# A change to a kernel

A Trainium2 kernel in raw Bass. Each change is traced through the code before it is run; then its result is given, and at the end why.

## The inputs

From the reference program:

~~~python
D_MODEL = 1024
BATCH = 1
SEQ = 512
DEPTH = 2
CHUNK = 64
N_MIXERS = 2
FOX_HEADS = 8
FOX_HEAD_DIM = D_MODEL // FOX_HEADS
Q_BLOCK = 128
RET_HEADS = 4
RET_QK_DIM = D_MODEL // RET_HEADS
RET_V_DIM = 2 * D_MODEL // RET_HEADS
D_FF = -(-8 * D_MODEL // (3 * 256)) * 256
ROPE_BASE = 10000.0
EPS = 1e-6
N_FOX_LAYERS = (DEPTH + 1) // 2
N_RET_LAYERS = DEPTH // 2
N_NSA_LAYERS = (DEPTH + N_MIXERS - 1) // N_MIXERS
N_DIFF_LAYERS = DEPTH // N_MIXERS
REL_BUCKETS = 32
REL_MAX_DIST = 128
N_BIAS_MAPS = 16
NSA_HEADS = 16
NSA_GROUPS = 4
NSA_HPG = NSA_HEADS // NSA_GROUPS
NSA_HEAD_DIM = D_MODEL // NSA_HEADS
NSA_WIDTH = NSA_HEADS * NSA_HEAD_DIM
NSA_KV = NSA_GROUPS * NSA_HEAD_DIM
CMP_BLOCK = 32
CMP_STRIDE = 16
CMP_HIDDEN = 2 * NSA_HEAD_DIM
SEL_BLOCK = 64
SEL_TOPK = 8
WINDOW = 512
NSA_QBLOCK = 64
NSA_SPLIT_SIZES = [NSA_WIDTH] + [NSA_KV] * 6 + [3 * NSA_HEADS, NSA_WIDTH]
NSA_IN = sum(NSA_SPLIT_SIZES)
DIFF_HEADS = 8
DIFF_HALF = D_MODEL // (2 * DIFF_HEADS)
def setup_inputs(seed=0):
    out = dict(first_inputs(seed))
    for name, value in second_inputs(seed + 1).items():
        if name != "x":
            out[name + "_2"] = value
    return out
def setup_inputs(seed=0):
    import zlib
    import numpy as np
    out = dict(_drawn_inputs(seed))
    spreads = {}
    factors = {}
    for name, (base, spread) in spreads.items():
        noise = np.random.default_rng([zlib.crc32(name.encode()), seed]).standard_normal(out[name].shape)
        drawn = base * np.exp(spread * noise) if base else spread * noise
        out[name] = __import__('jax').numpy.asarray(drawn.astype(out[name].dtype))
    for name, factor in factors.items():
        out[name] = (out[name] * factor).astype(out[name].dtype)
    return out
~~~

## The kernel

This version passes the check below. Parts that the changes do not touch are left out, as marked.

~~~python
import math
from contextlib import ExitStack
import numpy as np
import concourse.bass as bass
from concourse import mybir
F32 = mybir.dt.float32
F32R = mybir.dt.float32r
ACT = mybir.ActivationFunctionType
ALU = mybir.AluOpType
AX = mybir.AxisListType
S = 512
D = 1024
# ... lines 13 to 18 left out
RAW_SLOTS, HL_SLOTS = 4, 5
# ... lines 20 to 52 left out
def weight_chunks():
    chunks = []
    def block8(name, *cols):
        nk = 1024 // sum(n for _, n in cols)
        for r0 in range(0, D, nk * 128):
            chunks.append((name, r0, nk, cols))
# ... lines 59 to 102 left out
CHUNKS = weight_chunks()
class Tally:
# ... lines 105 to 113 left out
    def up(self, name, *keys, step=1):
        v = self.count.get(name, 0) + step
        self.count[name] = v
        for key in keys:
            self.value[name, key] = v
        self.newest[name.split("_")[0]] = (name, v)
        return self.sem(name), step
    def at(self, name, key):
        if self.counting:
            return self.sem(name), 0
        return self.sem(name), self.value[name, key]
# ... lines 125 to 140 left out
    def wait_ge(self, sem, value):
        if value and self.met.get(id(sem), 0) < value:
            self.met[id(sem)] = value
            self.do.wait_ge(sem, value)
# ... lines 145 to 148 left out
    for engine in ("pe", "act", "dve", "pool"):
# ... lines 150 to 152 left out
def memory(nc, ctx, I, C, out, scratch, kept):
    M = Memory()
    M.I, M.C, M.scratch = I, C, scratch
    M.kept = kept.rearrange("(t p) n -> p t n", p=128)
    M.x_rows = I["x"][0].rearrange("(t p) n -> p t n", p=128)
    M.out_rows = out[0].rearrange("(t p) n -> p t n", p=128)
    M.W = {
        "fox": I["fox_w_in"][0], "foxo": I["fox_w_out"][0], "ret": I["ret_w_in"][0], "reto": I["ret_w_out"][0],
        "ffi0": I["ffn_w_in"][0], "ffi1": I["ffn_w_in"][1], "ffo0": I["ffn_w_out"][0], "ffo1": I["ffn_w_out"][1],
        "nsa": I["nsa_w_in_2"][0], "nsao": I["nsa_w_out_2"][0], "diff": I["diff_w_in_2"][0], "diffo": I["diff_w_out_2"][0],
    }
    n = [0]
    def sb(stack, name, shape, dt=F32):
        n[0] += 1
        return stack.enter_context(nc.sbuf_tensor(f"{name}_{n[0]}", shape, dt))
    M.bank = [ctx.enter_context(nc.psum_tensor(f"bank{i}", [128, 512], F32)) for i in range(8)]
    with ExitStack() as stack:
        late_keys, late_values = sb(stack, "klx", [128, 4, S], F32R), sb(stack, "vcmp", [128, 4, 4, 64])
    M.X = sb(ctx, "x", [128, 4, D])
    M.HTh, M.HTl = sb(ctx, "hTh", [128, 8, S], F32R), sb(ctx, "hTl", [128, 8, S], F32R)
    M.ident = sb(ctx, "ident", [128, 128])
    M.xn = [sb(ctx, "xn", [128, D]) for _ in range(2)]
    M.raw = [sb(ctx, "raw", [128, 1024]) for _ in range(RAW_SLOTS)]
    M.hl = [(sb(ctx, "wh", [128, 1024], F32R), sb(ctx, "wl", [128, 1024], F32R)) for _ in range(HL_SLOTS)]
    M.smalls = sb(ctx, "smalls", [128, CELLS, 4])
    M.spare = [M.xn[k // 2][:, k % 2 * S:k % 2 * S + S] for k in range(4)]
    def norm_rows(stack):
        return sb(stack, "gain", [128, D]), sb(stack, "junk", [128, 512]), sb(stack, "cells", [128, 4, 8])
    M.norm = {}
# ... lines 182 to 199 left out
        M.ffn = [ffn()]
# ... lines 201 to 217 left out
    with ExitStack() as hold:
        a = M.nsa = Memory()
        a.Q0 = sb(hold, "qn", [128, 8, S], F32R)
        with ExitStack() as stack:
# ... lines 222 to 227 left out
            a.BT = [sb(stack, "bt", [128, 896]) for _ in range(2)]
# ... lines 229 to 259 left out
def chunk_views(M, n):
    _, _, nk, cols = CHUNKS[n]
    width = sum(k for _, k in cols)
# ... lines 263 to 269 left out
def turned(norm):
    def ready(k, t):
        for tt in (range(4) if t is None else (t,)):
            yield "act_ht", (norm, tt, k // 4)
            yield "dve_ht", (norm, tt, k // 4)
    return ready
def sp_program(sp, T, M):
    at, up = T.at, T.up
    def load_x(t):
        sp.do.dma_start(M.X[:, t, :], M.x_rows[:, t, :]).then_inc(*up(f"x{t}", "x", step=16))
    def load_weights(n):
        name, r0, nk, cols = CHUNKS[n]
        width = sum(k for _, k in cols)
# ... lines 283 to 287 left out
        for c0, k in cols:
# ... lines 289 to 313 left out
    at, up, I = T.at, T.up, M.I
# ... lines 315 to 331 left out
    at, up, f = T.at, T.up, M.fox
# ... lines 333 to 347 left out
    at, up, b = T.at, T.up, M.bias
# ... lines 349 to 356 left out
    at, up, r = T.at, T.up, M.ret
# ... lines 358 to 371 left out
                    *up("pool_rope", (w, n + 1), ("pair", c)))
                c += 1
    T.note("pool", "ret attention")
    T.note("pool", "ret gates")
    T.note("pool", "ret")
def pool_nsa(pool, T, M):
    at, up, a, I = T.at, T.up, M.nsa, M.I
    T.note("pool", "ffn1")
    T.note("pool", "nsa heads")
    stage_begins(pool, T, "ffn1")
    pool.do.dma_start(a.any[:, :], M.C["c_any"]).then_inc(*up("ldany", "any", step=16))
    pool.do.dma_start(M.kept, M.X[:, :, :]).then_inc(*up("stx", "kept", step=16))
    def load_bt(h):
        src = bass.AP(tensor=M.scratch.tensor, offset=M.scratch.offset + h * 1024, ap=[[1, 128], [1, 896]])
        pool.wait_ge(*at("ldscr", "scratch"))
        if h >= 2:
            pool.wait_ge(*at("act_exp", ("nsa", h - 2, 1, 3)))
        pool.do.dma_start(a.BT[h % 2][:, :], src).then_inc(*up(f"bt{h % 2}", h, step=16))
    def load_w1(n):
        src = I[f"nsa_cmp_w1_{n}_2"][0].rearrange("(t p) n -> p t n", p=128)
        for c in range(2):
            pool.do.dma_start(M.xn[c][:, :].rearrange("p (t n) -> p t n", t=8), src[:, 8 * c:8 * c + 8, :]).then_inc(
                *up(f"ldw1{n}", "w1", step=16))
    load_bt(0)
    for w in range(2):
        pool.do.memset(a.kvc[w][64:128, 0:4, 511:512], 0.0).then_inc(*up("pool_pad", (w, 0)))
        pool.wait_ge(*at("pool_pad", (w, 0)))
        pool.do.memset(a.kvc[w][:, 4, :], 0.0).then_inc(*up("pool_pad", (w, 1)))
        pool.wait_ge(*at("pool_pad", (w, 1)))
    for w, n in enumerate("kv"):
        pool.do.dma_start(a.per[:, w, :], I[f"nsa_cmp_pe_{n}_2"][0]).then_inc(*up("ldpe", "pe", step=16))
    for w, n in enumerate("kv"):
        for c in range(2):
            pool.do.dma_start(a.w2[:, w, c * 64:c * 64 + 64], I[f"nsa_cmp_w2_{n}_2"][0]).then_inc(*up("ldw2", "w2", step=16))
    pool.wait_ge(*at("stx", "kept"))
    pool.do.memset(a.vcmp[:, :, :, :], 0.0).then_inc(*up("pool_pad", "values"))
    pool.wait_ge(*at("pe_turned", ("n4", 2, 1)))
    pool.wait_ge(*at("pe_turned", ("n4", 3, 1)))
    load_w1("k")
    pool.wait_ge(*at("pe_cmp", ("hidden", 0)))
    load_w1("v")
    def weigh(n):
        h, br, i = n // 8, n // 4 % 2, n % 4
        buf, cell = a.rows[n % 6][:, 0:128 * (i + 1)], M.smalls[:, n % CELLS, 2:3]
        pool.wait_ge(*at("dve_gate", "any"))
        pool.wait_ge(*at("dve_recip", ("nsa", n)))
        pool.do.tensor_scalar(buf, buf, cell, a.gate[:, i, 3 * h + 1 + br:3 * h + 2 + br], ALU.mult, ALU.mult).then_inc(
            *up("pool_weigh", n))
# ... lines 420 to 432 stand in the diff
            pool.wait_ge(*at("pool_cmp", (h, "gate")))
            pool.do.tensor_tensor(x[:, :, 0:31], x[:, :, 0:31], y[:, :, 2:3].to_broadcast([128, 4, 31]), ALU.mult).then_inc(
                *up("pool_cmp", (h, "weighed")))
    def after(n):
        h, br, i = n // 8, n // 4 % 2, n % 4
        if br == 1 and i == 3 and h % 2:
            t = h // 2
            oh, ol = attended(M, t)
            pool.wait_ge(*at("act_o", t))
            pool.do.tensor_tensor(ol, a.prod[:, :], oh.bitcast(F32), ALU.subtract).then_inc(*up("pool_o", t))
    for n in range(128 + 6):
        if n < 128:
            scores(n)
        if 0 <= n - 1 < 128:
            weigh(n - 1)
        if 0 <= n - 6 < 128:
            after(n - 6)
    T.note("pool", "nsa attention")
def pool_residual(pool, T, M):
    stage_begins(pool, T, "nsa attention")
    for t in range(4):
        pool.do.dma_start(M.X[:, t, :], M.kept[:, t, :]).then_inc(*T.up(f"ldx{t}", "back", step=16))
def pool_diff(pool, T, M):
    at, up, d, I = T.at, T.up, M.diff, M.I
    T.note("pool", "nsa")
    stage_begins(pool, T, "nsa")
    for n, m in enumerate(("q1", "k1", "q2", "k2")):
        pool.do.dma_start(d.lq[:, n, :], I[f"diff_lambda_{m}_2"][0].partition_broadcast(128)).then_inc(*up("ldlq", "lq", step=16))
    pool.do.dma_start(d.subr[:, :], I["diff_subln_2"][0].rearrange("(t p) -> t p", p=128)).then_inc(*up("ldsub", "row", step=16))
    def load_bt(h):
        for m in range(2):
            k = 2 * h + m
            src = bass.AP(tensor=M.scratch.tensor, offset=M.scratch.offset + k * 1024 + 384, ap=[[1, 128], [1, 512]])
            if h >= 2:
                pool.wait_ge(*at("act_exp", ("diff", 4 * (h - 2) + 3, m)))
            pool.do.dma_start(d.BT[k % 4][:, :], src).then_inc(*up(f"btd{k % 4}", k, step=16))
    def weigh(n):
        i = n % 4
        b0, r0 = d.rows[n % 6][:, 0:128 * (i + 1)], M.smalls[:, 2 * n % CELLS, 2:3]
        r1 = M.smalls[:, (2 * n + 1) % CELLS, 2:3]
        if i < 3:
            pool.wait_ge(*at("dve_recip", ("diff", n, 0)))
            pool.do.tensor_scalar(b0, b0, r0, None, ALU.mult).then_inc(*up("pool_weigh", ("diff", n, 0)))
        pool.wait_ge(*at("dve_recip", ("diff", n, 1)))
        pool.wait_ge(*at("dve_lam", "lambda"))
        pool.do.tensor_scalar(r1, r1, d.lam[:, 4:5], None, ALU.mult).then_inc(*up("pool_weigh", ("diff", n, 1)))
    for n in range(32 + 1):
        if n == 0:
            load_bt(0)
        if n < 32 and n % 4 == 1 and n // 4 + 1 < 8:
            load_bt(n // 4 + 1)
        if n >= 1:
            weigh(n - 1)
    T.note("pool", "diff")
def halves(M):
    return lambda k: (M.HTh[:, k, :], M.HTl[:, k, :])
def pe_bank(pe, T, b):
    for name, key in pe.free[b]:
        pe.wait_ge(*T.at(name, key))
def pe_weights(pe, T, n):
    pe.wait_ge(*T.at("act_hi", n))
    pe.wait_ge(*T.at("dve_lo", n))
def pe_product(pe, T, M, tag, mode, rows, operand, ready, width, freed, late=None):
    banks = T.bank[tag] = pe.banks4()
    n_out = max(1, width // 128) if mode == "F" else 4
    if late:
        pe_late(pe, T, M, late)
    k0 = 0
    while k0 < rows:
        n = pe.use
        pe.use += 1
        wh, wl, nk = chunk_views(M, n)
        first, last = k0 == 0, k0 + nk == rows
        for o in range(n_out):
            b = banks[o]
            if first:
                pe_bank(pe, T, b)
            pe_weights(pe, T, n)
            for k in range(nk):
                for name, key in ready(k0 + k, None if mode == "F" else o):
                    pe.wait_ge(*T.at(name, key))
                h, l = operand(k0 + k)
                if mode == "F":
                    f1 = min(width, o * 128 + 128)
                    x, y = wh[:, k, o * 128:f1], wl[:, k, o * 128:f1]
                    dst, parts = M.bank[b][0:f1 - o * 128, :], [(x, h), (x, l), (y, h)]
                else:
                    dst, cols = M.bank[b][:, 0:width], slice(o * 128, o * 128 + 128)
                    parts = [(h[:, cols], wh[:, k, :]), (h[:, cols], wl[:, k, :]), (l[:, cols], wh[:, k, :])]
                for q, (x, y) in enumerate(parts):
                    stop = last and k == nk - 1 and q == 2
                    done = k == nk - 1 and q == 2 and o == n_out - 1
                    i = pe.do.matmul(dst, x, y, start=first and k == 0 and q == 0, stop=stop)
                    if stop or done:
                        i.then_inc(*T.up("pe_product", *[(tag, o)] * stop, *[("chunk", n)] * done))
# ... lines 528 to 534 stand in the diff
    pe.use += 4
    for o in range(4):
        c, cols = 0, slice(o * 128, o * 128 + 128)
        for tag, bs in zip(tags, banks):
            pe_bank(pe, T, bs[o])
            k0, each = 0, 4 // len(tags)
            for cc in range(each):
                n, wh, wl, nk = chunks[c]
                if c == 3 and late:
                    for t in late[1].get(o, ()):
# ... lines 545 to 554 stand in the diff
                                         stop=cc == each - 1 and end)
                        if end:
                            i.then_inc(*T.up("pe_product", *[(tag, o)] * (cc == each - 1), *[("chunk", n)] * (o == 3)))
                k0 += nk
                c += 1
        for tag, bs in zip(tags, banks):
            pe.free[bs[o]] = freed(tag, o)
        if closes:
            norm, lag = closes
            if o >= lag:
                pe_turn(pe, T, M, norm, o - lag)
def pe_by_half(pe, T, M, tag, ready, freed, late):
    banks = T.bank[tag] = pe.banks4()
    chunks = [(pe.use + c, *chunk_views(M, pe.use + c)) for c in range(2)]
    pe.use += 2
    for o in range(2):
        pe_bank(pe, T, banks[o])
    for half in range(2):
        cols = slice(half * 256, half * 256 + 256)
        for c, (n, wh, wl, nk) in enumerate(chunks):
            pe_weights(pe, T, n)
            for o in range(2):
                f = slice(o * 128, o * 128 + 128)
                for k in range(nk):
                    kk = c * nk + k
                    for t in (2 * half, 2 * half + 1):
                        for name, key in ready(kk, t):
                            pe.wait_ge(*T.at(name, key))
                    h, l = M.HTh[:, kk, cols], M.HTl[:, kk, cols]
                    for q, (x, y) in enumerate([(wh, h), (wh, l), (wl, h)]):
                        end = k == nk - 1 and q == 2
                        i = pe.do.matmul(M.bank[banks[o]][:, cols], x[:, k, f], y, start=half == 0 and kk == 0 and q == 0,
                                         stop=half == 1 and c == 1 and end, skip_group_check=True)
                        if end:
                            i.then_inc(*T.up("pe_product", *[(tag, o)] * (half == 1 and c == 1),
                                             *[("chunk", n)] * (half == 1 and o == 1)))
                if half == 1 and c == 1:
                    pe.free[banks[o]] = freed(o)
        if half == 0:
            pe_late(pe, T, M, late)
def pe_late(pe, T, M, late):
    norm, tiles = late
    for some in tiles.values():
        for t in some:
            pe_turn(pe, T, M, norm, t)
def pe_turn(pe, T, M, norm, t):
    b = M.xn[t % 2]
    for half in range(2):
# ... lines 603 to 623 left out
def pe_fox(pe, T, M):
    at, up, f, h_ = T.at, T.up, M.fox, halves(M)
    ready = turned("n0")
    pe.flip ^= 1
    pe_by_tile(pe, T, M, ["fox v0"], h_, ready, lambda tag, o: [("dve_out", (tag, o))], late=("n0", {1: (2,), 2: (3,)}))
    pe_product(pe, T, M, "fox f", "F", 8, h_, ready, 8, dve_frees("dve_f", "fox f"))
    pe_product(pe, T, M, "fox q0", "F", 8, h_, ready, 512, dve_frees("act_out", "fox q0"))
    pe_product(pe, T, M, "fox k0", "F", 8, h_, ready, 512, dve_frees("dve_out", "fox k0"))
    pe_product(pe, T, M, "fox q4", "F", 8, h_, ready, 512, dve_frees("act_out", "fox q4"))
    pe_product(pe, T, M, "fox k4", "F", 8, h_, ready, 512, dve_frees("dve_out", "fox k4"))
    pe_product(pe, T, M, "fox v1", "T", 8, h_, ready, 512, dve_frees("dve_out", "fox v1"))
# ... lines 635 to 682 left out
    pe_by_tile(pe, T, M, ["fox out1"], h_, o_ready, lambda tag, o: [("dve_x", (tag, o))], closes=("n1", 1))
    T.note("pe", "fox")
def pe_ffn(pe, T, M, i, late, closes):
    at, up, f, ready, h_ = T.at, T.up, M.ffn[i], turned(late[0]), halves(M)
    def gate(g):
        n, a, b = FFG[g][1], f"gate{i}{g}", f"up{i}{g}"
        if g == 0:
            pe_by_half(pe, T, M, a, ready, dve_frees("act_silu", a), late)
        else:
            pe_product(pe, T, M, a, "F", 8, h_, ready, n, dve_frees("act_silu", a))
        pe_product(pe, T, M, b, "F", 8, h_, ready, n, dve_frees("dve_up", b))
    def down(g):
        def operand(k):
# ... lines 696 to 699 left out
        if g == 5:
            pe_by_tile(pe, T, M, tags, operand, a_ready, lambda tag, o: [("dve_x", (tag, o))], closes=closes)
            return
        for tag in tags:
            pe_product(pe, T, M, tag, "T", FFG[g][1] // 128, operand, a_ready, 512, dve_frees("dve_x", tag))
# ... lines 705 to 720 left out
def pe_ret(pe, T, M):
    at, up, r, h_ = T.at, T.up, M.ret, halves(M)
    ready = turned("n2")
    pe.flip ^= 1
    pe_by_tile(pe, T, M, ["ret v0"], h_, ready, lambda tag, o: [("act_out", (tag, o))], late=("n2", {2: (3,)}))
    for half in range(2):
        for w in range(2):
            pe_product(pe, T, M, f"ret qk{half}{w}", "F", 8, h_, ready, 512,
                       lambda o: [("dve_rope", (w, half * 4 + o, "sin")), ("dve_rope", (w, half * 4 + o, "cos"))])
        pe_product(pe, T, M, f"ret v{1 + half}", "T", 8, h_, ready, 512, dve_frees("act_out", f"ret v{1 + half}"))
    pe_product(pe, T, M, "ret v3", "T", 8, h_, ready, 512, dve_frees("act_out", "ret v3"))
# ... lines 732 to 759 left out
    for h in range(4):
        pe_product(pe, T, M, f"ret g{h}", "T", 8, h_, ready, 512, dve_frees("act_silu", f"ret g{h}"))
# ... lines 762 to 773 left out
    def out_group(g):
        base = g % 2 * 4
        def operand(k):
# ... lines 777 to 780 left out
        if g == 3:
            pe_by_tile(pe, T, M, tags, operand, y_ready, lambda tag, o: [("dve_x", (tag, o))], closes=("n3", 1))
            return
        for tag in tags:
            pe_product(pe, T, M, tag, "T", 4, operand, y_ready, 512, dve_frees("dve_x", tag))
# ... lines 786 to 791 left out
def pe_nsa(pe, T, M):
    at, up, a, h_ = T.at, T.up, M.nsa, halves(M)
    ready = turned("n4")
    pe_by_tile(pe, T, M, ["nsa v"], h_, ready, lambda tag, o: [("dve_out", (tag, o))], late=("n4", {1: (2,), 2: (3,)}))
    pe_product(pe, T, M, "nsa c", "F", 8, h_, ready, 512, lambda o: [("act_kvc", o), ("dve_kvc", o)])
# ... lines 797 to 800 left out
        i = pe.do.transpose(M.bank[b][0:64, w * 32:w * 32 + 32], a.per[:, w, :], M.ident[0:32, 0:32])
    i.then_inc(*up("pe_cmp", "positions"))
    pe.free[b] = [("dve_pe", 1)]
    pe_product(pe, T, M, "nsa sw", "F", 8, h_, ready, 512, lambda o: [("act_k", o), ("dve_k", o)])
    def hidden(w):
        b = T.bank["nsa hidden", w] = pe.banks4()[0]
        pe_bank(pe, T, b)
        pe.wait_ge(*at(f"ldw1{'kv'[w]}", "w1"))
        pe.wait_ge(*at("dve_pe", 1))
        for o in (2 * w, 2 * w + 1):
            pe.wait_ge(*at("act_kvc", o))
            pe.wait_ge(*at("dve_kvc", o))
        pe.wait_ge(*at("pool_pad", (1, 1)))
        for t in range(16):
            i = pe.do.matmul(M.bank[b][:, 0:155].rearrange("p (g c) -> p g c", g=5),
                             M.xn[t // 8][:, t % 8 * 128:t % 8 * 128 + 128], a.kvc[w][:, :, 2 * t:2 * t + 481:16],
                             start=t == 0, stop=t == 15)
        i.then_inc(*up("pe_cmp", ("hidden", w)))
        pe.free[b] = [("act_hid", w)]
    hidden(0)
    pe_product(pe, T, M, "nsa gate", "F", 8, h_, ready, 48, dve_frees("act_gate", "nsa gate"))
    pe_product(pe, T, M, "nsa z0", "F", 8, h_, ready, 512, dve_frees("act_z", "nsa z0"))
    hidden(1)
    b = T.bank["nsa gates"] = pe.banks4()[0]
    pe_bank(pe, T, b)
    pe.wait_ge(*at("act_gate", ("nsa gate", 0)))
    for t in range(4):
        i = pe.do.transpose(M.bank[b][:, t * 48:t * 48 + 48], a.gtf[:, t * 128:t * 128 + 128], M.ident[0:48, 0:48])
    i.then_inc(*up("pe_cmp", "gates"))
    pe.free[b] = [("dve_gate", "copy")]
    b = T.bank["nsa keys"] = pe.banks4()[0]
    pe_bank(pe, T, b)
    for w in range(2):
        pe.wait_ge(*at("act_hid", w))
    pe.wait_ge(*at("ldw2", "w2"))
    pe.do.matmul(M.bank[b][:, 0:124], a.w2[:, 0, :], a.hid[:, 0, :], start=True, stop=True).then_inc(*up("pe_cmp", "keys"))
    pe.free[b] = [("act_kcmp", "hi"), ("dve_kcmp", "lo")]
    b = T.bank["nsa values"] = pe.banks4()[0]
    pe_bank(pe, T, b)
    for g in range(4):
        i = pe.do.matmul(M.bank[b][0:31, g * 64:g * 64 + 64], a.hid[:, 1, g * 31:g * 31 + 31], a.w2[:, 1, 0:64],
                         start=True, stop=True)
    i.then_inc(*up("pe_cmp", "values"))
    pe.free[b] = [("dve_vcmp", "values")]
    pe_product(pe, T, M, "nsa z4", "F", 8, h_, ready, 512, dve_frees("act_z", "nsa z4"))
    for base in (0, 4):
        pe_product(pe, T, M, f"nsa q{base}", "F", 8, h_, ready, 512,
                   lambda o: [("act_qhi", base + o), ("dve_qlo", base + o)])
# ... lines 849 to 856 stand in the diff
            qs = slice(i * 128, i * 128 + 128)
            pe.do.matmul(M.bank[3][:, qs], query(M, h)[:, qs], a.kcmp[:, :, :], start=True, stop=False)
            t = pe.do.matmul(M.bank[3][:, qs], query(M, h)[:, qs], a.kcml[:, :, :], start=False, stop=True)
        t.then_inc(*up("pe_cmp", ("scores", h)))
        pe.free[3] = [("dve_cmp", (h, "biased"))]
# ... lines 862 to 870 stand in the diff
        pe.do.matmul(M.bank[b][:, 0:L], query(M, h)[:, qs], a.k[br][:, g, 0:L], start=True, stop=False)
        pe.do.matmul(M.bank[b][:, 0:L], query(M, h)[:, qs], a.kl[br][:, g, 0:L], start=False, stop=True).then_inc(
            *up("pe_score", ("nsa", n)))
        pe.free[b] = [("dve_max", ("nsa", n))]
    def turn(n):
        h, br, i = n // 8, n // 4 % 2, n % 4
        b, buf = 4 + n % 2, a.rows[n % 6]
        pe_bank(pe, T, b)
        pe.wait_ge(*at("pool_weigh", n))
        for k in range(i + 1):
# ... lines 881 to 887 stand in the diff
                *up("pe_cmp", ("turned", h)))
            pe.free[3] = [("act_pc", h)]
    def after(n):
        h, br, i = n // 8, n // 4 % 2, n % 4
        g, par, t = h // 4, h % 2, h // 2
        rows, b = slice(64 * par, 64 * par + 64), 6 + t % 2
        if br == 0 and i == 0:
            pe_bank(pe, T, b)
            pe.wait_ge(*at("dve_out", ("nsa v", 3)))
        pe.wait_ge(*at("dve_pt" if i == 3 else "act_pt", ("nsa", n)))
        for j in range(i + 1):
            m = pe.do.matmul(M.bank[b][rows, i * 128:i * 128 + 128], a.V[:, j, br * 256 + g * 64:br * 256 + g * 64 + 64],
                             a.pT[n % 6][:, j, :], start=br == 0 and i == 0 and j == 0, stop=False, skip_group_check=True)
        m.then_inc(*up("pe_pv", ("nsa", n)))
        if br == 1 and i == 3:
            pe.wait_ge(*at("act_pc", h))
            pe.wait_ge(*at("dve_vcmp", "values"))
            for k in range(4):
                m = pe.do.matmul(M.bank[b][rows, k * 128:k * 128 + 128], a.vcmp[:, k, g, :], a.pcT[:, :], start=False, stop=k == 3,
                                 skip_group_check=True)
            m.then_inc(*up("pe_pv", ("nsa head", h)))
            if par == 1:
                pe.free[b] = [("dve_o", t)]
    for p in range(0, 128 + 6, 2):
        for n in (p, p + 1):
            if n < 128:
                scores(n)
        for n in (p - 4, p - 3):
            if 0 <= n < 128:
                turn(n)
        if p >= 8 and p % 4 == 0:
            for n in range(p - 8, p - 4):
                after(n)
    T.note("pe", "nsa attention")
    def o_operand(k):
        return attended(M, k)
    def o_ready(k, t):
        return [("act_o", k), ("pool_o", k)]
    pe_product(pe, T, M, "post0 0", "T", 8, o_operand, o_ready, 512, lambda o: [("act_sum", ("post0", o, 0)), ("dve_y", ("post0", o, 0))])
    pe_by_tile(pe, T, M, ["post0 1"], o_operand, o_ready, lambda tag, o: [("act_sum", ("post0", o, 1)), ("dve_y", ("post0", o, 1))],
               closes=("n5", 2))
    T.note("pe", "nsa")
def pe_diff(pe, T, M):
    at, up, d, h_ = T.at, T.up, M.diff, halves(M)
    ready = turned("n5")
    pe.flip ^= 1
    pe_by_tile(pe, T, M, ["diff v0"], h_, ready, lambda tag, o: [("dve_out", (tag, o))], late=("n5", {1: (2,), 2: (3,)}))
    pe_product(pe, T, M, "diff v1", "T", 8, h_, ready, 512, dve_frees("dve_out", "diff v1"))
# ... lines 936 to 940 left out
    for base in (0, 4):
        pe_product(pe, T, M, f"diff z{base}", "F", 8, h_, ready, 512, dve_frees("act_z", f"diff z{base}"))
    for base in (0, 4):
        pe_product(pe, T, M, f"diff q{base}", "F", 8, h_, ready, 512, dve_frees("act_out", f"diff q{base}"))
        pe_product(pe, T, M, f"diff k{base}", "F", 8, h_, ready, 512, dve_frees("dve_out", f"diff k{base}"))
# ... lines 946 to 997 left out
    pe_by_tile(pe, T, M, ["post1 1"], h_, o_ready, lambda tag, o: [("act_sum", ("post1", o, 1)), ("dve_y", ("post1", o, 1))])
def act_split(act, T, M):
# ... lines 1000 to 1003 left out
    _, _, nk, cols = CHUNKS[n]
    m = nk * sum(k for _, k in cols)
# ... lines 1006 to 1013 left out
def act_product(act, T, M, chunks, n_out=0, take=None):
# ... lines 1015 to 1019 left out
def act_by_tile(act, T, M, take=None, late=None):
    for o in range(4):
        if late:
            for t in late[1].get(o, ()):
                act_turn(act, T, M, late[0], t)
# ... lines 1025 to 1032 left out
def act_squares(act, T, M, norm, t, half, src, name, key):
# ... lines 1034 to 1036 left out
    act.wait_ge(*T.at(name, key))
# ... lines 1038 to 1083 left out
def act_fox(act, T, M):
    at, up, f = T.at, T.up, M.fox
    act_by_tile(act, T, M, late=("n0", {1: (2,), 2: (3,)}))
# ... lines 1087 to 1137 left out
def act_ffn(act, T, M, i, late):
    at, up, f = T.at, T.up, M.ffn[i]
# ... lines 1140 to 1156 left out
    for t in late[1]:
        act_turn(act, T, M, late[0], t)
# ... lines 1159 to 1197 left out
def act_ret(act, T, M):
    at, up, r = T.at, T.up, M.ret
# ... lines 1200 to 1207 left out
    act_by_tile(act, T, M, take_v(0), late=("n2", {2: (3,)}))
# ... lines 1209 to 1256 left out
def act_nsa(act, T, M):
    at, up, a = T.at, T.up, M.nsa
    bank = T.bank
    act_by_tile(act, T, M, late=("n4", {1: (2,), 2: (3,)}))
# ... lines 1261 to 1270 left out
            own = slice(64 * g2, 64 * g2 + 64)
            act.do.activation(dst[own, 2 * (o % 2) + g2, :], M.bank[bank["nsa sw"][o]][own, :], ACT.Copy).then_inc(
                *up("act_k", (o, g2), o))
    def take_z(base):
        def take(o):
            act.wait_ge(*at("pe_product", (f"nsa z{base}", o)))
            if base:
                act.wait_ge(*at("dve_pe", 1))
                act.wait_ge(*at("pe_cmp", "values"))
                act.wait_ge(*at("pe_cmp", "gates"))
            act.do.activation(a.Z[:, base + o, :], M.bank[bank[f"nsa z{base}"][o]][:, :], ACT.Silu).then_inc(*up("act_z", (f"nsa z{base}", o)))
        return take
    def take_gate(o):
        act.wait_ge(*at("pe_product", ("nsa gate", 0)))
        act.do.activation(a.gtf, M.bank[bank["nsa gate"][0]][0:48, :], ACT.Sigmoid).then_inc(*up("act_gate", ("nsa gate", 0)))
    def hidden(w):
        act.wait_ge(*at("pe_cmp", ("hidden", w)))
        act.wait_ge(*at("dve_pev", w))
        act.do.activation(a.hid[:, w, :], M.bank[bank["nsa hidden", w]][:, 0:124], ACT.Silu, bias=a.pev[:, w:w + 1]).then_inc(*up("act_hid", w))
    def take_q(base):
        def take(o):
            t, b = base + o, o % 2
            r = 64 * (t // 2 % 2)
            hi = M.xn[0][:, b * S:b * S + S]
            act.wait_ge(*at("pe_product", (f"nsa q{base}", o)))
            act.wait_ge(*at("pe_cmp", ("hidden", 1)))
            if t >= 2:
                act.wait_ge(*at("act_q", t - 2))
                act.wait_ge(*at("dve_q", t - 2))
                act.wait_ge(*at("dve_qlo", t - 2))
            act.do.activation(hi.bitcast(F32R), M.bank[bank[f"nsa q{base}"][o]][:, :], ACT.Copy, scale=0.125).then_inc(*up("act_qhi", t))
            act.wait_ge(*at("act_qhi", t))
            for par in range(2):
                act.do.activation(query(M, 2 * t + par)[r:r + 64, :], hi[64 * par:64 * par + 64, :], ACT.Copy).then_inc(*up("act_q", t))
        return take
    act_product(act, T, M, 4, 4, take_c)
    act_product(act, T, M, 4, 4, take_sw)
    hidden(0)
    act_product(act, T, M, 1, 1, take_gate)
    act_product(act, T, M, 4, 4, take_z(0))
    hidden(1)
    act.wait_ge(*at("pe_cmp", "keys"))
    act.do.activation(a.kcmp[:, :, 0:31], M.bank[bank["nsa keys"]][:, 0:124].rearrange("p (g c) -> p g c", g=4), ACT.Copy).then_inc(
        *up("act_kcmp", "hi"))
    act_product(act, T, M, 4, 4, take_z(4))
    act_product(act, T, M, 4, 4, take_q(0))
    act_product(act, T, M, 4, 4, take_q(4))
    T.note("act", "nsa heads")
# ... lines 1319 to 1325 stand in the diff
        act.wait_ge(*at("dve_max", ("nsa", n)))
        act.do.activation(buf, buf, ACT.Exp, bias=mx, scale=-1.0, accum_out=sm).then_inc(*up("act_exp", ("nsa", n), ("nsa", h, br, i)))
    def turned_out(n):
        h, br, i = n // 8, n // 4 % 2, n % 4
        if i < 3:
            act.wait_ge(*at("pe_pt", ("nsa", n)))
            if n >= 6:
# ... lines 1333 to 1339 stand in the diff
            act.do.activation(a.pcT[:, :], M.bank[3][:, 0:128], ACT.Copy).then_inc(*up("act_pc", h))
    def after(n):
        h, br, i = n // 8, n // 4 % 2, n % 4
        if br == 1 and i == 3 and h % 2:
            act.wait_ge(*at("dve_o", h // 2))
            act.do.activation(attended(M, h // 2)[0], a.prod[:, :], ACT.Copy).then_inc(*up("act_o", h // 2))
    for n in range(128 + 6):
        if n < 128:
            exp(n)
        if 0 <= n - 4 < 128:
            turned_out(n - 4)
        if 0 <= n - 6 < 128:
            after(n - 6)
    T.note("act", "nsa attention")
    stage_begins(act, T, "nsa attention")
    def take_post(half):
        banks = T.bank[f"post0 {half}"]
        def take(o):
            act_squares(act, T, M, "post0", o, half, M.bank[banks[o]][:, :], "pe_product", (f"post0 {half}", o))
            if half:
                act_between(act, T, M, "post0", "n5", o)
        return take
    act_product(act, T, M, 4, 4, take_post(0))
    act_by_tile(act, T, M, take_post(1))
    T.note("act", "nsa")
def act_diff(act, T, M):
    at, up, d = T.at, T.up, M.diff
    bank = T.bank
    act_by_tile(act, T, M, late=("n5", {1: (2,), 2: (3,)}))
    act_product(act, T, M, 4)
    stage_begins(act, T, "nsa")
    act.wait_ge(*at("dve_lam", "dots"))
    act.do.activation(d.lam[:, 2:4], d.lam[:, 0:2], ACT.Exp).then_inc(*up("act_lam", "exp"))
    def take_z(base):
        def take(o):
            act.wait_ge(*at("pe_product", (f"diff z{base}", o)))
            act.do.activation(d.Z[:, base + o, :], M.bank[bank[f"diff z{base}"][o]][:, :], ACT.Silu).then_inc(*up("act_z", (f"diff z{base}", o)))
        return take
    def take_q(base):
        def take(o):
            act.wait_ge(*at("pe_product", (f"diff q{base}", o)))
            act.do.activation(d.qT[:, base + o, :], M.bank[bank[f"diff q{base}"][o]][:, :], ACT.Copy, scale=0.125).then_inc(
                *up("act_out", (f"diff q{base}", o)))
        return take
    for base in (0, 4):
        act_product(act, T, M, 4, 4, take_z(base))
    for base in (0, 4):
        act_product(act, T, M, 4, 4, take_q(base))
# ... lines 1388 to 1436 left out
def dve_split(dve, T, M):
# ... lines 1438 to 1441 left out
    _, _, nk, cols = CHUNKS[n]
    m = nk * sum(k for _, k in cols)
    wh, wl = M.hl[n % HL_SLOTS]
    dve.wait_ge(*T.at("act_hi", n))
    dve.do.tensor_tensor(wl[:, 0:m], M.raw[n % RAW_SLOTS][:, 0:m], wh[:, 0:m].bitcast(F32), ALU.subtract).then_inc(*T.up("dve_lo", n))
# ... lines 1447 to 1450 left out
def dve_product(dve, T, M, chunks, n_out=0, take=None):
# ... lines 1452 to 1456 left out
def dve_by_tile(dve, T, M, take=None, late=None):
    for o in range(4):
        if late:
            for t in late[1].get(o, ()):
                dve_turn(dve, T, M, late[0], t)
# ... lines 1462 to 1547 left out
def dve_fox(dve, T, M):
    at, up, f = T.at, T.up, M.fox
# ... lines 1550 to 1572 left out
    dve_by_tile(dve, T, M, take_v(0), late=("n0", {1: (2,), 2: (3,)}))
# ... lines 1574 to 1639 left out
def dve_ffn(dve, T, M, i, late):
    at, up, f = T.at, T.up, M.ffn[i]
# ... lines 1642 to 1655 left out
    for t in late[1]:
        dve_turn(dve, T, M, late[0], t)
# ... lines 1658 to 1712 left out
def dve_ret(dve, T, M):
    at, up, r = T.at, T.up, M.ret
# ... lines 1715 to 1732 left out
    dve_by_tile(dve, T, M, late=("n2", {2: (3,)}))
# ... lines 1734 to 1749 left out
    def normalise(h, i):
        m = h * 4 + i
        mean, var, (v, y, a, o, nm) = r.mv[:, m, 0:1], r.mv[:, m, 1:2], (r.cell[:, c, m:m + 1] for c in range(5))
        key = (h, i)
        dve.wait_ge(*at("pe_pv", ("ret", h, i)))
        dve.do.bn_stats(r.bst[:, m, :], M.bank[4 + i][:, :]).then_inc(*up("dve_ycell", (key, "stats")))
        dve.wait_ge(*at("dve_ycell", (key, "stats")))
        dve.do.bn_aggr(r.mv[:, m, :], r.bst[:, m, :]).then_inc(*up("dve_ycell", (key, "mean")))
        dve.wait_ge(*at("dve_ycell", (key, "mean")))
        dve.do.tensor_scalar(v, var, 1.0, EPS, ALU.mult, ALU.add).then_inc(*up("dve_ycell", (h, i, "v")))
        dve.wait_ge(*at("act_yroot", (h, i)))
        dve.do.reciprocal(y, a).then_inc(*up("dve_ycell", (key, "y")))
        dve.wait_ge(*at("dve_ycell", (key, "y")))
        dve.do.tensor_tensor(a, y, y, ALU.mult).then_inc(*up("dve_ycell", (key, "yy")))
        dve.wait_ge(*at("dve_ycell", (key, "yy")))
        dve.do.scalar_tensor_tensor(out=a, in0=a, scalar=-0.5, in1=v, op0=ALU.mult, op1=ALU.mult).then_inc(*up("dve_ycell", (key, "half")))
        dve.wait_ge(*at("dve_ycell", (key, "half")))
        dve.do.scalar_tensor_tensor(out=o, in0=a, scalar=1.5, in1=y, op0=ALU.add, op1=ALU.mult).then_inc(*up("dve_ycell", (key, "o")))
        dve.wait_ge(*at("dve_ycell", (key, "o")))
# ... lines 1769 to 1805 left out
def dve_nsa(dve, T, M):
    at, up, a, bank = T.at, T.up, M.nsa, T.bank
# ... lines 1808 to 1830 left out
    def take_q(base):
        def take(o):
            t, b = base + o, o % 2
            r = 64 * (t // 2 % 2)
            hi, lo = (x[:, b * S:b * S + S] for x in M.xn)
            dve.wait_ge(*at("act_qhi", t))
            if t >= 2:
                dve.wait_ge(*at("dve_q", t - 2))
            dve.do.scalar_tensor_tensor(out=lo, in0=M.bank[bank[f"nsa q{base}"][o]][:, :], scalar=0.125, in1=hi, op0=ALU.mult,
                                        op1=ALU.subtract).then_inc(*up("dve_qlo", t))
            dve.wait_ge(*at("dve_qlo", t))
            for par in range(2):
                dve.do.tensor_copy(query(M, 2 * t + par)[64 - r:128 - r, :], lo[64 * par:64 * par + 64, :]).then_inc(*up("dve_q", t))
        return take
    dve_by_tile(dve, T, M, take_v, late=("n4", {1: (2,), 2: (3,)}))
    dve_product(dve, T, M, 4, 4, take_c)
    dve.wait_ge(*at("pe_cmp", "positions"))
    dve.wait_ge(*at("pool_pad", (1, 1)))
    for w in range(2):
        src = M.bank[bank["nsa positions"]][0:64, w * 32:w * 32 + 32]
        dve.do.tensor_copy(a.kvc[w][0:64, 4, 0:32], src).then_inc(*up("dve_pe", w))
        dve.do.tensor_copy(a.kvc[w][64:128, 4, 0:31], src[:, 1:32]).then_inc(*up("dve_pe", w))
    dve_product(dve, T, M, 4, 4, take_sw)
    pev(0)
    dve_product(dve, T, M, 1)
    dve_product(dve, T, M, 4)
    pev(1)
    dve.wait_ge(*at("pe_cmp", "gates"))
    dve.do.tensor_copy(a.gate[:, :, :], M.bank[bank["nsa gates"]][:, 0:192].rearrange("p (t n) -> p t n", t=4)).then_inc(*up("dve_gate", "copy"))
    dve.wait_ge(*at("dve_gate", "copy"))
    dve.wait_ge(*at("ldany", "any"))
    dve.do.tensor_tensor(a.gate[:, :, 0:48:3], a.gate[:, :, 0:48:3], a.any[:, :].unsqueeze(2).to_broadcast([128, 4, 16]),
                         ALU.mult).then_inc(*up("dve_gate", "any"))
    for x in (a.kcmp, a.kcml):
        dve.do.memset(x[:, :, 31:32].bitcast(F32), 0.0).then_inc(*up("dve_kcmp", "nought"))
    dve.wait_ge(*at("act_kcmp", "hi"))
    dve.do.tensor_tensor(a.kcml[:, :, 0:31], M.bank[bank["nsa keys"]][:, 0:124].rearrange("p (g c) -> p g c", g=4),
                         a.kcmp[:, :, 0:31].bitcast(F32), ALU.subtract).then_inc(*up("dve_kcmp", "lo"))
    dve.wait_ge(*at("pe_cmp", "values"))
    dve.wait_ge(*at("pool_pad", "values"))
    for k in range(4):
        dve.do.tensor_copy(a.vcmp[32 * k:32 * k + 31, k, :, :], M.bank[bank["nsa values"]][0:31, 0:256].rearrange("p (g n) -> p g n", g=4)).then_inc(
            *up("dve_vcmp", "values"))
    dve_product(dve, T, M, 4)
    dve_product(dve, T, M, 4, 4, take_q(0))
    dve_product(dve, T, M, 4, 4, take_q(4))
    T.note("dve", "nsa heads")
    stage_begins(dve, T, "nsa heads")
    for x in a.sc:
        dve.do.memset(x[:, :, 31:32], 0.0).then_inc(*up("dve_cmp", "nought"))
# ... lines 1881 to 1901 stand in the diff
        if n >= CELLS:
            dve.wait_ge(*at("pool_weigh", n - CELLS))
        dve.do.tensor_tensor_reduce(a.rows[n % 6][:, 0:L], M.bank[n % 3][:, 0:L], lag_bias(a.BT[h % 2], 896, 511 + 128 * i, L),
                                    -1.0, BIG, ALU.add, ALU.min, M.smalls[:, n % CELLS, 0:1]).then_inc(*up("dve_max", ("nsa", n)))
    def total(n):
        dve.wait_ge(*at("act_exp", ("nsa", n)))
        dve.do.reciprocal(M.smalls[:, n % CELLS, 2:3], M.smalls[:, n % CELLS, 1:2]).then_inc(*up("dve_recip", ("nsa", n)))
    def turned_out(n):
        if n % 4 == 3:
            dve.wait_ge(*at("pe_pt", ("nsa", n)))
            if n >= 6:
                dve.wait_ge(*at("pe_pv", ("nsa", n - 6)))
            dve.do.tensor_copy(a.pT[n % 6][:, :, :], M.bank[4 + n % 2][:, :].rearrange("p (k c) -> p k c", k=4)).then_inc(
                *up("dve_pt", ("nsa", n)))
    def after(n):
        h, br, i = n // 8, n // 4 % 2, n % 4
        if br == 1 and i == 3 and h % 2:
            t = h // 2
            dve.wait_ge(*at("pe_pv", ("nsa head", h)))
            dve.wait_ge(*at("act_z", (f"nsa z{t // 4 * 4}", t % 4)))
            if t:
                dve.wait_ge(*at("pool_o", t - 1))
            dve.do.tensor_tensor(a.prod[:, :], M.bank[6 + t % 2][:, :], a.Z[:, t, :], ALU.mult).then_inc(*up("dve_o", t))
    for n in range(128 + 6):
        if n < 128:
            largest(n)
        if 0 <= n - 1 < 128:
            total(n - 1)
        if 0 <= n - 4 < 128:
            turned_out(n - 4)
        if 0 <= n - 6 < 128:
            after(n - 6)
    T.note("dve", "nsa attention")
    dve.x = ["back"] * 4
    stage_begins(dve, T, "nsa attention")
    def first(o):
        dve_post(dve, T, M, "post0", 0, o)
    def second(o):
        dve_post(dve, T, M, "post0", 1, o)
        dve_between(dve, T, M, "post0", "n5", o)
    dve_product(dve, T, M, 4, 4, first)
    dve_by_tile(dve, T, M, second)
    T.note("dve", "nsa")
def dve_diff(dve, T, M):
    at, up, d, bank = T.at, T.up, M.diff, T.bank
    def take_v(half):
        def take(o):
            stage_begins(dve, T, "nsa")
# ... lines 1950 to 1958 left out
    dve_by_tile(dve, T, M, take_v(0), late=("n5", {1: (2,), 2: (3,)}))
# ... lines 1960 to 2064 left out
        M = memory(nc, ctx, I, C, out, scratch, kept)
        T = Tally(nc, ctx)
# ... lines 2067 to 2084 left out
    arrays, I, C = {}, {}, {}
# ... lines 2086 to 2088 left out
        I[name] = nc.dram_tensor(f"in_{name}", a.shape, mybir.dt.from_np(a.dtype), kind="ExternalInput").ap()
# ... lines 2090 to 2098 left out
~~~

## The check

Each version is built for the chip and then run in the instruction-level simulator with its race detector on. The run must end, and the outputs must be finite and agree with the reference within bounds. A version can fail by a data race, a semaphore race, a deadlock, NaN or inf, wrong values, a read of memory that it has not written, or a refusal by the build. The simulator fills memory that was never written with NaN and refuses most reads of bytes that still belong to an earlier tile.

## Change 1, to the kernel above

~~~diff
--- before.py
+++ after.py
@@ -420,13 +420,13 @@
     def scores(n):
         h, br, i = n // 8, n // 4 % 2, n % 4
         x, y = a.sc[h % 2], a.scs[h % 2]
-        if br == 0 and i == 0:
+        if br == 0 and i == 2:
             pool.wait_ge(*at("dve_cmp", (h, "max")))
             pool.do.tensor_tensor(x[:, :, 0:31], x[:, :, 0:31], y[:, :, 0:1].to_broadcast([128, 4, 31]), ALU.subtract).then_inc(
                 *up("pool_cmp", (h, "less")))
         if br == 0 and i == 1 and h + 1 < 16:
             load_bt(h + 1)
-        if br == 0 and i == 2:
+        if br == 1 and i == 0:
             pool.wait_ge(*at("dve_gate", "any"))
             pool.wait_ge(*at("dve_cmp", (h, "recip")))
             pool.do.tensor_tensor(y[:, :, 2], y[:, :, 2], a.gate[:, :, 3 * h], ALU.mult).then_inc(*up("pool_cmp", (h, "gate")))
@@ -528,7 +528,7 @@
             if last:
                 pe.free[b] = freed(o)
         k0 += nk
-def pe_by_tile(pe, T, M, tags, operand, ready, freed, late=None, closes=None):
+def pe_by_tile(pe, T, M, tags, operand, ready, freed, late=None, closes=None, mode="T"):
     banks = [pe.banks4() for _ in tags]
     T.bank.update(zip(tags, banks))
     chunks = [(pe.use + c, *chunk_views(M, pe.use + c)) for c in range(4)]
@@ -545,10 +545,13 @@
                         pe_turn(pe, T, M, late[0], t)
                 pe_weights(pe, T, n)
                 for k in range(nk):
-                    for name, key in ready(k0 + k, o):
+                    for name, key in ready(k0 + k, o if mode == "T" else None):
                         pe.wait_ge(*T.at(name, key))
                     h, l = operand(k0 + k)
-                    parts = [(h[:, cols], wh[:, k, :]), (h[:, cols], wl[:, k, :]), (l[:, cols], wh[:, k, :])]
+                    if mode == "F":
+                        parts = [(wh[:, k, cols], h), (wh[:, k, cols], l), (wl[:, k, cols], h)]
+                    else:
+                        parts = [(h[:, cols], wh[:, k, :]), (h[:, cols], wl[:, k, :]), (l[:, cols], wh[:, k, :])]
                     for q, (x, y) in enumerate(parts):
                         end = k == nk - 1 and q == 2
                         i = pe.do.matmul(M.bank[bs[o]][:, :], x, y, start=cc == 0 and k == 0 and q == 0,
@@ -849,8 +852,6 @@
     T.note("pe", "nsa heads")
     def cmp_scores(h):
         pe_bank(pe, T, 3)
-        pe.wait_ge(*at("act_q", h // 2))
-        pe.wait_ge(*at("dve_q", h // 2))
         pe.wait_ge(*at("act_kcmp", "hi"))
         pe.wait_ge(*at("dve_kcmp", "lo"))
         for i in range(4):
@@ -862,9 +863,11 @@
     def scores(n):
         h, br, i = n // 8, n // 4 % 2, n % 4
         g, b, L = h // 4, n % 3, 128 * (i + 1)
-        if br == 0 and i == 0:
+        if br == 0 and i == 2:
             cmp_scores(h)
         pe_bank(pe, T, b)
+        pe.wait_ge(*at("act_q", h // 2))
+        pe.wait_ge(*at("dve_q", h // 2))
         pe.wait_ge(*at("act_k", 2 * br + g // 2))
         pe.wait_ge(*at("dve_k", 2 * br + g // 2))
         qs = slice(i * 128, i * 128 + 128)
@@ -881,7 +884,7 @@
             t = pe.do.transpose(M.bank[b][:, k * 128:k * 128 + 128], buf[:, k * 128:k * 128 + 128], M.ident[:, :])
         t.then_inc(*up("pe_pt", ("nsa", n)))
         pe.free[b] = [("dve_pt" if i == 3 else "act_pt", ("nsa", n))]
-        if br == 0 and i == 2:
+        if br == 1 and i == 0:
             pe_bank(pe, T, 3)
             pe.wait_ge(*at("pool_cmp", (h, "weighed")))
             pe.do.transpose(M.bank[3][:, 0:128], a.sc[h % 2][:, :, :].rearrange("p i c -> p (i c)"), M.ident[:, :]).then_inc(
@@ -1319,7 +1322,7 @@
     stage_begins(act, T, "nsa heads")
     def exp(n):
         h, br, i = n // 8, n // 4 % 2, n % 4
-        if br == 0 and i == 0:
+        if br == 0 and i == 2:
             act.wait_ge(*at("pool_cmp", (h, "less")))
             act.do.activation(a.sc[h % 2][:, :, 0:31], a.sc[h % 2][:, :, 0:31], ACT.Exp).then_inc(*up("act_cmp", h))
         buf, mx, sm = a.rows[n % 6][:, 0:128 * (i + 1)], M.smalls[:, n % CELLS, 0:1], M.smalls[:, n % CELLS, 1:2]
@@ -1333,7 +1336,7 @@
                 act.wait_ge(*at("pe_pv", ("nsa", n - 6)))
             act.do.activation(a.pT[n % 6][:, 0:i + 1, :], M.bank[4 + n % 2][:, 0:128 * (i + 1)].rearrange("p (k c) -> p k c", k=i + 1),
                               ACT.Copy).then_inc(*up("act_pt", ("nsa", n)))
-        if br == 0 and i == 2:
+        if br == 1 and i == 0:
             act.wait_ge(*at("pe_cmp", ("turned", h)))
             if h:
                 act.wait_ge(*at("pe_pv", ("nsa head", h - 1)))
@@ -1881,21 +1884,21 @@
     def largest(n):
         h, br, i = n // 8, n // 4 % 2, n % 4
         L, x, y = 128 * (i + 1), a.sc[h % 2][:, :, 0:31], a.scs[h % 2]
-        if br == 0 and i == 0:
+        if br == 0 and i == 2:
             bias = bass.AP(tensor=a.BT[h % 2][:, :].tensor, offset=480, ap=[[896, 128], [128, 4], [-16, 31]])
             dve.wait_ge(*at("pe_cmp", ("scores", h)))
-            dve.wait_ge(*at(f"bt{h % 2}", h))
             if h >= 2:
                 dve.wait_ge(*at("pe_cmp", ("turned", h - 2)))
             dve.do.tensor_tensor(x, M.bank[3][:, :].rearrange("p (i g c) -> p i g c", i=4, g=4)[:, :, h // 4, 0:31], bias,
                                  ALU.add).then_inc(*up("dve_cmp", (h, "biased")))
             dve.wait_ge(*at("dve_cmp", (h, "biased")))
             dve.do.tensor_reduce(y[:, :, 0], x, AX.X, ALU.max).then_inc(*up("dve_cmp", (h, "max")))
-        if br == 0 and i == 2:
+        if br == 1 and i == 0:
             dve.wait_ge(*at("act_cmp", h))
             dve.do.tensor_reduce(y[:, :, 1], x, AX.X, ALU.add).then_inc(*up("dve_cmp", (h, "sum")))
             dve.wait_ge(*at("dve_cmp", (h, "sum")))
             dve.do.reciprocal(y[:, :, 2], y[:, :, 1]).then_inc(*up("dve_cmp", (h, "recip")))
+        dve.wait_ge(*at(f"bt{h % 2}", h))
         dve.wait_ge(*at("pe_score", ("nsa", n)))
         if n >= 6:
             dve.wait_ge(*at("pe_pt", ("nsa", n - 6)))
~~~

### Trace

1. Hunks in order.
 - Pool `scores`: the "less" subtraction moves from (br 0, i 0) to (0,2), and gate/weighed from (0,2) to (1,0). It touches `a.sc`, `a.scs` and `pool_cmp`.
 - `pe_by_tile`: gains `mode="T"` and an "F" branch (operand roles, ready key).
 - `cmp_scores`: loses its `act_q`/`dve_q` waits.
 - PE `scores`: calls `cmp_scores` at (0,2) and gains those two waits for every n.
 - PE `turn`: the bank 3 transpose moves to (1,0).
 - ACT `exp`: the `act_cmp` exponent moves to (0,2). ACT `turned_out`: the `act_pc` copy moves to (1,0).
 - DVE `largest`: bias/max move to (0,2), sum/recip to (1,0), and the `bt` wait becomes unconditional and later in the function.

2. `pe_by_tile`. Every printed call, such as `pe_by_tile(pe, T, M, ["nsa v"], h_, ready, ...)`, passes no `mode`, so `o if mode == "T" else None` gives `o` and `parts` is the old list. The "F" branch is not taken by any printed caller. No instruction changes here.

3. Do the removed query waits leave a read uncovered? `cmp_scores(h)` now runs inside scores(8h+2). Scores(8h) and scores(8h+1) ran before it on PE, each with `pe.wait_ge(*at("act_q", h // 2))` and `dve_q` for the same h. For h=0: scores(0) waits for act_q 0 and dve_q 0, then scores(1), then `cmp_scores(0)`. A wait stops everything behind it in that engine's instruction stream, so the later read is covered. Ordinary scores(0), formerly covered by `cmp_scores`, now has its own waits ahead of its matmuls. The kcmp waits stay inside `cmp_scores`, which is the only reader of `a.kcmp` and `a.kcml`.

4. The `bt` wait. The bias AP reads `a.BT[h % 2]` at n=8h+2, now with no `bt` wait ahead of it in that call. Is the table loaded? Largest(8h) executed `dve.wait_ge(*at(f"bt{h % 2}", h))` before its own reduce, two trips earlier on the same engine. For h=0 that is bt0 at 16, for h=2 bt0 at 32. Reuse of the slot: `load_bt(h+2)` waits for act_exp (h,1,3), which follows dve_max(8h+7). DVE had already waited for "biased" of h on its own semaphore before issuing that one, so the late bias read is ordered too.

5. Chain within a head, with h=1 (n from 8).
 - PE p=10: `cmp_scores(1)` increments pe_cmp scores.
 - DVE 10: waits for it, biased, waits, max.
 - Pool 10: waits for max, less.
 - ACT 10: waits for less, exponent, act_cmp.
 - DVE 12: waits for act_cmp, sum, waits, recip.
 - Pool 12: waits for recip, gate, waits for gate, weighed.
 - PE `turn(12)` at p=16: waits for weighed and transposes.
 - ACT `turned_out(12)` at trip 16: waits for turned, copies to `pcT`.
 Each write of x or y is preceded by a wait on its last reader or writer. Pool's overwrite of x waits for recip, which comes after sum.

6. Bank 3 and the double buffers. PE order is scores 1 (p=10), turned 1 (p=16), scores 2 (p=18). At p=16, scores(16) and scores(17) precede turn(12), but `cmp_scores(2)` belongs to n=18, so bank 3 is not rewritten early. Its `pe_bank(pe, T, 3)` waits for act_pc 1, and the transpose waits for biased 1 through `pe.free[3]`. The PSUM page's warning about two engines in one bank is met by those waits. For `a.sc[h%2]`, DVE at h=3 (n=26) waits for turned 1, issued at p=16; this covers x, and y as well, since weighed precedes turned. The order of increments on pe_cmp still alternates scores h, turned h, so the counts stay monotone on one engine. The same holds for dve_cmp and pool_cmp.

7. `pcT`. act_pc(h) at ACT 8h+8 waits for pe_pv "nsa head" h-1. PE runs after(8h-1) at p=8h+4, ahead of turn(8h+4) at p=8h+8. The use in after(8h+7) falls at p=8h+12 and waits for act_pc h. Distance is sufficient both ways.

8. Could later placement close a cycle? Around head h:
 - PE p=8h+2 `cmp_scores(h)` needs act_pc(h-1), which is ACT trip 8h. That needs exp(8h) from DVE 8h, pe_pt(8h-4) and turned(h-1), both in PE p=8h. PE p=8h needs dve_max(8h-2) for scores(8h+1), pool_weigh(8h-4) and (8h-3) from Pool trips 8h-3 and 8h-2, and weighed(h-1) from Pool 8h-4. All are earlier trips.
 - DVE 8h+2 waits for pe_pt(8h-4), from PE p=8h.
 - DVE 8h+4 waits for act_cmp(h), ACT 8h+2. ACT had before it turned_out(8h-3), needing PE p=8h.
 - Pool 8h+2 needs DVE max(h), issued before DVE's `pool_weigh` wait of that trip. So the hidden CELLS value cannot tie those two together.
 - PE p=8h+4 after(8h-1) needs dve_pt(8h-1), DVE 8h+3, which needs pe_pt(8h-1) at PE p=8h+2. turn(8h-1) needs bank 5 freed by act_pt(8h-3), ACT 8h+1.
 - DVE 8h+5 (odd h-1) waits for head h-1, PE p=8h+4, whose scores(8h+5) needs dve_max(8h+2). That is earlier.
 Every edge points to an earlier trip or earlier place in the trip.

9. First trip: h=0 has no `turned` wait, and scores(0) to scores(1) run before `cmp_scores(0)`. DVE's `stage_begins` and the memsets of `a.sc` precede largest(0). Pool's first `load_bt(1)` at n=1 takes no act_exp wait beyond `if h >= 2`, as it writes BT[1], unread so far. Pool's first touch of `a.rows` in weigh(0) waits for dve_recip 0.

10. Last trip: h=15, (1,0) is n=124. PE turn(124) runs at p=128, below 134. ACT turned_out(124) runs at trip 128. PE after(124..127) runs at p=132, the last p, and waits for act_pc 15. The newest increments per engine at the "nsa attention" notes remain pe_pv, act_o, dve_o and pool_o. The left-out body of `stage_begins` is not judged.

11. Values: same operations on the same operands, with the column 31 memset kept, so no result should change. Operands and engines are unchanged, so no new legality question arises; Pool still touches only SBUF.

12. Weighing: no fault was found. The riskiest new access is the bias read of `a.BT` at n=8h+2 without its own wait; it is closed by `dve.wait_ge(*at(f"bt{h % 2}", h))` in largest(8h). Next is bank 3 reuse, closed by `pe.free[3] = [("act_pc", h)]`. The change is expected to pass.

Verdict before the run: it passes the check (chance of passing: 92 in 100).

### Result

The version passed the check. It also gave the right result on a Trainium2 chip.

## Why change 1 passed

A near version failed with a data race:

~~~text
RaceCondition: Single-core race (core 0)
READ(bt_95) without proper synchronization with prior op WRITE(bt_95) that updates s_bt1 to 16, but this READ only waited on s_bt1 >= 0. The prior op is SDMA packets on SWDGE queue 0 (qPoolDynamic) engines 0,1,2,3,4,5,6,7,8,9,10,11,12,13,14,15 (#27 on engine 0).
Prior Instruction I-18690 :  PL DMACopy out=[dt.float32@bt_95_set:[[896, 128], [1, 896]]] in=[dt.float32@bias_by_lag_set+1024:[[1, 128], [1, 896]]] queue=qPoolDynamic mode=Copy oob_is_err=True cce_op=AluOpType.bypass single_packet=False ant_dge_precooked=False  update:S[s_bt1]+=16
[cut]
~~~

From that version to this one:

~~~diff
--- before.py
+++ after.py
@@ -1888,5 +1888,4 @@
             bias = bass.AP(tensor=a.BT[h % 2][:, :].tensor, offset=480, ap=[[896, 128], [128, 4], [-16, 31]])
             dve.wait_ge(*at("pe_cmp", ("scores", h)))
-            dve.wait_ge(*at(f"bt{h % 2}", h))
             if h >= 2:
                 dve.wait_ge(*at("pe_cmp", ("turned", h - 2)))
@@ -1900,4 +1899,5 @@
             dve.wait_ge(*at("dve_cmp", (h, "sum")))
             dve.do.reciprocal(y[:, :, 2], y[:, :, 1]).then_inc(*up("dve_cmp", (h, "recip")))
+        dve.wait_ge(*at(f"bt{h % 2}", h))
         dve.wait_ge(*at("pe_score", ("nsa", n)))
         if n >= 6:
~~~

The place most easily broken is the score bias table. `largest` reads `a.BT[h % 2]` for every n, through `lag_bias(a.BT[h % 2], ...)`, and the change moves the bias block from i == 0 to i == 2. If the wait on `bt` had travelled with that block, the reduces at n=8h and n=8h+1 would, from h=1 on, read the table with nothing behind them. The line `dve.wait_ge(*at(f"bt{h % 2}", h))`, now outside the block and ahead of every reduce, keeps it right: DVE meets it first at n=8h, and the moved bias read at n=8h+2 comes behind it in the same stream.

The near version has the wait inside the moved block, beside `("scores", h)`. Its message shows a read of `bt_95` that "only waited on s_bt1 >= 0" against the Pool-queue DMA that raises `s_bt1` to 16. That value is table h=1, so the read is likely the reduce at n=8 or n=9; the message is cut before naming it. The rule, that a wait for a DMA's full count shows its data to be there, fits the message and agrees with the Trainium skill's DMA page. The query waits moved likewise: they now stand in `scores` for every n.

The trace in hindsight. Steps 3 and 4 decided it: the three waits that left the old blocks (`act_q`, `dve_q` and `bt`) still precede the first reader, at n=8h. The passing run closes the doubts on slot reuse, bank 3 and a cycle.

One statement in step 3 is false as worded: `cmp_scores` is not the only reader of `a.kcmp`, since DVE's subtraction into `a.kcml` reads it too, behind its own wait on `("act_kcmp", "hi")`. It is the only reader on PE in the printed code, so the conclusion stands. The edges that step 8 lists do point to earlier trips or places.

Step 9 rested on unprinted `stage_begins`; step 10 left it unjudged. Step 8 argued `CELLS` without its value.

To carry over. When a block that carries a wait is moved later in a loop, list every other reader on that engine that relied on the wait, and check that each still meets it before its first read.
